# A change to a kernel

A Trainium2 kernel in raw Bass. Each change is traced through the code before it is run; then its result is given, and at the end why.

## The inputs

From the reference program:

~~~python
D_MODEL = 1024
BATCH = 1
SEQ = 256
DEPTH = 1
DEC_BATCH = 8
DEC_SEQ = 4
PAST_LEN = 2048
PAGE_SIZE = 128
LRU_WIDTH = D_MODEL
LRU_HEADS = 16
LRU_HEAD_DIM = LRU_WIDTH // LRU_HEADS
CONV_WIDTH = 4
LRU_C = 8.0
POOL_WIDTH = D_MODEL
POOL_WINDOWS = (2, 4, 8, 16)
POOL_GROUPS = len(POOL_WINDOWS)
POOL_GROUP_DIM = POOL_WIDTH // POOL_GROUPS
POOL_BUF = max(POOL_WINDOWS) - 1
N_EXPERTS = 32
TOP_K = 4
D_EXPERT = D_MODEL
SWIGLU_LIMIT = 7.0
SWIGLU_ALPHA = 1.702
PLE_DIM = 256
EPS = 1e-6
IN_COLS = LRU_WIDTH + POOL_WIDTH + 2 * D_MODEL
kernel_name = "hybrid_rglru_pool_moe_decode_step"
~~~

The reference program's inputs, by name, type and shape:

~~~text
x_prompt: float32 [1, 256, 1024]
x_sample: float32 [8, 4, 1024]
p_prompt: float32 [1, 1, 256, 256]
p_sample: float32 [1, 8, 4, 256]
state_lru_h: float32 [1, 8, 1024]
state_conv: float32 [1, 8, 3, 1024]
state_pool: float32 [1, 8, 15, 1024]
g_mix: float32 [1, 1024]
w_in: float32 [1, 1024, 4096]
conv_w: float32 [1, 4, 1024]
conv_b: float32 [1, 1024]
w_rg_a: float32 [1, 16, 64, 64]
b_rg_a: float32 [1, 1024]
w_rg_x: float32 [1, 16, 64, 64]
b_rg_x: float32 [1, 1024]
lru_lambda: float32 [1, 1024]
pool_w: float32 [1, 4, 256, 256]
pool_scale: float32 [1, 1024]
w_proj_a: float32 [1, 1024, 1024]
w_proj_b: float32 [1, 1024, 1024]
w_out: float32 [1, 1024, 1024]
g_moe: float32 [1, 1024]
w_router: float32 [1, 1024, 32]
b_router: float32 [1, 32]
w_gate_up: float32 [1, 32, 1024, 2048]
b_gate_up: float32 [1, 32, 2048]
w_down: float32 [1, 32, 1024, 1024]
b_down: float32 [1, 32, 1024]
g_ple: float32 [1, 1024]
w_ple_gate: float32 [1, 1024, 1024]
w_ple: float32 [1, 256, 1024]
g_ple_post: float32 [1, 1024]
g_final: float32 [1024]
~~~

## The kernel

This version passes the check below. Parts that the changes do not touch are left out, as marked.

~~~python
from contextlib import ExitStack
import concourse.bass as bass
from concourse import mybir
ALU = mybir.AluOpType
ACT = mybir.ActivationFunctionType
AX = mybir.AxisListType
F32 = mybir.dt.float32
BF16 = mybir.dt.bfloat16
I32 = mybir.dt.int32
U32 = mybir.dt.uint32
P = 128
D = 1024
KC = D // P
# ... lines 14 to 26 left out
NE = 32
TOPK = 4
CAP = 64
PASSES = -(-NTOK // CAP)
NCH = NE * PASSES
LIMIT, ALPHA = 7.0, 1.702
# ... lines 33 to 35 left out
SLOTS = 8
FRONT = [("in", 0, 0), ("in", 2, 1), ("in", 4, 2), ("in", 1, 3), ("in", 3, 4), ("in", 5, 5),
# ... lines 38 to 40 left out
CHUNK = {("gate", 0): (0, 3, 0), ("gate", 1): (0, 3, 1), ("hT", 1): (0, 3, 2),
         ("up", 0): (1, 3, 0), ("up", 1): (1, 3, 1), ("out", 1): (1, 3, 2),
# ... lines 43 to 60 left out
GU_PIECES, PIECES = KC // 2, KC // 2 + 2
# ... lines 62 to 65 left out
BIAS_ROWS = BIAS_PARTS * NE
V_GMIX, V_CW, V_CB, V_BRA, V_BRX, V_LAM, V_PS, V_GMOE, V_GPLE = 0, 8, 40, 48, 56, 64, 72, 80, 88
NVEC = 96
# ... lines 69 to 74 left out
    return next((k for k in range(n) if k not in AHEAD and ring_turn(k) == at), None)
def tail_place(n):
    return MOE_SLOT[(n - EXTRAS) % SLOTS]
def front_pieces():
    uses, turn = [0] * SLOTS, {}
    for w, j, s in FRONT:
        turn[(w, j)] = (s, uses[s])
        uses[s] += 1
    return turn
def z_order():
# ... lines 85 to 90 stand in the diff
def pool_behind(n):
    return n // 6 - 1 if n % 6 == 1 and 6 < n < 30 else None
def plan_psum():
    turns, uses = {}, [0] * 8
    ring, at = [0, 1, 2, 7], [0]
    def take(name, bank=None):
        if bank is None:
            bank = ring[at[0] % 4]
            at[0] += 1
        turns[name] = (bank, uses[bank])
        uses[bank] += 1
    for c in range(KC - 1):
        take(("uT", c), [0, 1, 2, 7, 3, 4, 5][c])
    take("vec0", 6)
    take(("uT", KC - 1), 6)
# ... lines 106 to 109 left out
    for n, c in enumerate(order):
# ... lines 111 to 114 left out
        if gates_behind(n) is not None:
            for i in range(4):
                take(("gate", gates_behind(n), i), 3 + i)
        if pool_behind(n) is not None:
# ... lines 119 to 136 left out
    for i, name in enumerate(late):
        bank = 4 + (i % 4 if name != ("sum", 2) else 0)
        turns[name] = (bank, uses[bank] + 2 * LATE_QUAD * (2 if bank in B_X else 1) + late_uses[bank])
        late_uses[bank] += 1
    return turns, uses, late_uses
# ... lines 142 to 146 left out
    bank, uses, first = CHUNK[kind, s]
# ... lines 148 to 152 left out
def hybrid_layer(nc, x_prompt, x_sample, p_prompt, p_sample, state_lru_h, state_conv, state_pool,
# ... lines 154 to 158 left out
    turns, bank_uses, late_uses = plan_psum()
    ctx = ExitStack()
    with ctx:
        def sb(name, shape, dt=F32):
            return ctx.enter_context(nc.sbuf_tensor(name, shape, dt))
        def sem(name):
            return ctx.enter_context(nc.semaphore(name))
        ps = ctx.enter_context(nc.psum_tensor("ps", [P, 8, 512], F32))
        ring = sb("ring", [P, SLOTS, KC, 512])
# ... lines 168 to 170 left out
        uT, ya, yb, ga, gb = (work[:, i, :].rearrange("p (c t) -> p c t", c=KC) for i in range(5))
        ident = sb("ident", [P, P])
        before = sb("before", [P, P], BF16)
# ... lines 174 to 176 left out
        spare = ring[:, 6:8, :, :].rearrange("p s a b -> p (s a b)")
# ... lines 178 to 185 left out
        vec = sb("vec", [P, NVEC])
# ... lines 187 to 193 left out
        fold = sb("fold", [P, P])
# ... lines 195 to 226 left out
        raw_vec = work[:, 4, 0:P]
# ... lines 228 to 234 left out
        up = flat_w[:, 1536:2048]
# ... lines 236 to 265 left out
        x2T = ring[:, tail_place(4), :, 0:NTOK]
        y_tok = ring[:, tail_place(5), 0:6, :].rearrange("p a b -> p (a b)").rearrange("p (t d) -> p t d", t=TT)
        sig = ring[:, tail_place(6), 0:2, :]
        square_tail = ring[:, tail_place(7), 0:2, :].rearrange("p a b -> p (a b)")
        landed = [sem(f"ring_landed{s}") for s in range(SLOTS)]
        filled = [sem(f"psum_filled{b}") for b in range(8)]
        emptied = [sem(f"psum_emptied{b}") for b in range(8)]
        x_landed = [sem(f"x_landed{t}") for t in range(TT)]
        extra_landed = [sem(f"extra_landed{x}") for x in range(EXTRAS)]
        h_kept = sem("h_kept")
# ... lines 276 to 282 stand in the diff
        consts_set = sem("consts_set")
# ... lines 284 to 290 stand in the diff
        xc_ready = sem("xc_ready")
        decay_ready = sem("decay_ready")
        decay_gated = sem("decay_gated")
        square_ready = sem("square_ready")
        mult_ready = sem("mult_ready")
        h_scanned = sem("h_scanned")
        ya_ready = sem("ya_ready")
        mixed_ready = sem("mixed_ready")
        merged_ready = sem("merged_ready")
        x_back = sem("x_back")
# ... lines 301 to 323 left out
        fold_set = sem("fold_set")
# ... lines 325 to 348 left out
        def quarter(q):
            rows = ring[:, tail_place(q // 2), :, :].rearrange("p a b -> p (a b)").rearrange("p (k c) -> p k c", k=4)
            return rows[:, 2 * (q % 2):2 * (q % 2) + 2, :]
# ... lines 352 to 354 left out
        def whole_piece(q):
            return ring[:, MOE_SLOT[q], :, :].rearrange("p a b -> p (a b)")
        def place(Q, i, q):
            at = STREAM.index((i, q))
# ... lines 359 to 362 left out
        def extra_piece(Q, i, q):
            n = Q * QUAD_PIECES + STREAM.index((i, q)) if isinstance(Q, int) else None
# ... lines 365 to 367 left out
        def wait_expert_piece(eng, Q, i, q):
            extra = extra_piece(Q, i, q)
            if extra is not None:
# ... lines 371 to 375 left out
            rows = whole_piece(s)
            return [rows[:, D * k:D * k + D] for k in range(4)]
# ... lines 378 to 381 left out
        def wait_filled(eng, name):
            bank, turn = turns[name]
            eng.wait_ge(filled[bank], turn + 1)
            return bank
        def wait_read(eng, name):
            bank, turn = turns[name]
# ... lines 388 to 394 left out
        def chunk_filled(eng, kind, m, s):
            bank, turn = chunk_turn(kind, m, s)
            eng.wait_ge(filled[bank], turn + (bank_uses[bank] + 1))
            return bank
# ... lines 399 to 403 left out
        def sums_before(bank, m, late, final=False):
# ... lines 405 to 419 left out
            def __init__(self, eng, s):
                self.eng, self.s, self.n = eng, s, 0
            def __call__(self, ins):
                ins.then_inc(self.s, 1)
                self.n += 1
                return self.n
            def need(self, n):
                self.eng.wait_ge(self.s, n)
            def link(self, ins):
                self.need(self(ins))
# ... lines 430 to 436 stand in the diff
                    else v.rearrange("a k (c p) -> (a k c) p", p=P)
                eng.dma_start(raw_vec[at:at + rows.shape[0], :], rows).then_inc(vec_landed[part], 16)
        block = ctx.enter_context(nc.Block())
        @block.sync
        def _(sp):
            def piece(dst_slot, src):
                return sp.dma_start(ring[:, dst_slot, :, :], src.rearrange("(k p) c -> p k c", p=P))
            def front_piece_used(w, j):
                bank, turn = turns[last_product(w, j)]
                sp.wait_ge(filled[bank], turn + 1)
# ... lines 447 to 457 stand in the diff
                    for kind, wg in enumerate((w_rg_a, w_rg_x)):
                        heads = wg[0].rearrange("(c q) i j -> q i c j", q=2)
                        for q in range(2):
                            at = 64 * (q ^ kind)
                            sp.dma_start(gate_a[64 * q:64 * q + 64, :, at:at + 64], heads[q]) \
                                .then_inc(gates_landed, 16)
                    sp.wait_ge(hist_landed, 16 * 3)
                    sp.dma_start(poolw[:], pool_w[0].rearrange("g (k p) c -> p g k c", p=P)).then_inc(small_landed, 16)
                    sp.dma_start(wrouter[:], w_router[0].rearrange("(k p) e -> p k e", p=P)).then_inc(small_landed, 16)
                    sp.dma_start(brouter[:], b_router[0:1, :].partition_broadcast(P)).then_inc(small_landed, 16)
                if s in holder:
                    front_piece_used(*holder[s])
                piece(s, FRONT_IN[w][:, 512 * j:512 * j + 512]).then_inc(landed[s], 16)
# ... lines 471 to 473 left out
            def piece_used(i, q, quads):
                if q == GU_PIECES - 1 or q == PIECES - 1:
                    chunk_filled(sp, "up" if q < GU_PIECES else "out", quads * 2 + i // 2, i % 2)
                else:
                    sp.wait_ge(piece_used_up[q], quads * 4 + (i + 1))
# ... lines 479 to 482 left out
            def expert_piece(r, q, e):
# ... lines 484 to 488 left out
                sp.dma_start(whole_piece(r), src).then_inc(piece_landed[r], 16)
# ... lines 490 to 494 left out
            def piece_rows(n):
# ... lines 496 to 500 left out
                rows = 4 * P * (q - GU_PIECES)
                return w_down[0, e, rows:rows + 4 * P, :].rearrange("(p k) c -> p (k c)", k=4)
            def extra_rows(n, k, dst):
                sp.dma_start(dst, piece_rows(n)[:, D * k:D * k + dst.shape[1]]).then_inc(extra_landed[AHEAD[n]], 16)
            def extra_pieces():
                sp.wait_ge(bias_cast, BIAS_PARTS)
                sp.wait_ge(merged_ready, KC)
# ... lines 508 to 510 left out
                sp.wait_ge(h_kept, 1)
                extra_rows(SLOTS + 1, 0, flat_w[:, W:W + 2 * D])
            def extra_rest():
                sp.wait_ge(squares[1], TT + 1)
                extra_rows(SLOTS, 2, flat_u[:, 2 * D:3 * D])
                sp.wait_ge(comb_ready, 1)
# ... lines 517 to 529 left out
            wait_filled(sp, ("gate", 3, 3))
            wait_filled(sp, ("pool", PG - 1, 1))
            sp.wait_ge(h_scanned, PG)
            sp.wait_ge(mult_ready, PG)
            wait_read(sp, ("z", 15))
# ... lines 535 to 545 left out
            with sp.Fori(OPENING - 1, QUADS - 2) as quads:
                quad_pieces(quads, quads * 4 + 4)
            sp.wait_ge(passes_ready, 1)
            more = sp.value_load(passes_i[0:1, 1:2], min_val=0, max_val=PASSES - 1)
            with sp.If(more > 0):
                with sp.Fori(0, more) as c:
                    with sp.Fori(0, QUADS) as q4:
                        quad_pieces(c * QUADS + q4 + (QUADS - 2), q4 * 4)
            quad_pieces(more * QUADS + (QUADS - 2), LAST)
            for q in range(4):
                ring_place_used(more * QUADS + (QUADS - 1), q // 2)
                sp.dma_start(quarter(q), w_ple_gate[0][256 * q:256 * q + 256, :]
                             .rearrange("(k p) c -> p k c", p=P)).then_inc(t_landed, 16)
            for t in range(2):
                sp.wait_ge(y_ready, t + 1)
                sp.dma_start(y_prompt[0, P * t:P * t + P, :], y_tok[:, t, :]).then_inc(y_stored, 16)
            sp.wait_ge(y_ready, TT)
            for q in range(QUARTERS):
                sp.dma_start(y_sample.rearrange("b t d -> (b t) d")[:, QW * q:QW * q + QW],
                             y_tok[own_quarter(q), 2, 0:QW]).then_inc(y_stored, 16)
            sp.wait_ge(y_stored, 16 * (2 + QUARTERS))
        @block.gpsimd
        def _(pool):
            nc.gpsimd.memset(ident[:], 0.0).then_inc(pool_step, 1)
            nc.gpsimd.memset(before[:], 1.0).then_inc(pool_step, 1)
            pool.wait_ge(pool_step, 2)
            nc.gpsimd.affine_select(out=ident[:], in_=ident[:], compare_op=ALU.not_equal, fill=1.0, base=0,
                                    pattern=[[-1, P]], channel_multiplier=1).then_inc(consts_set, 1)
            nc.gpsimd.affine_select(out=before[:], in_=before[:], compare_op=ALU.is_gt, fill=0.0, base=0,
                                    pattern=[[1, P]], channel_multiplier=-1).then_inc(consts_set, 1)
            nc.gpsimd.memset(ones[:], 1.0).then_inc(consts_set, 1)
            nc.gpsimd.iota(iota_cap[:], pattern=[[1, CAP]], base=0, channel_multiplier=0,
                           allow_small_or_imprecise_dtypes=True).then_inc(consts_set, 1)
            nc.gpsimd.iota(iota_slot[:], pattern=[[1, CAP]], base=1, channel_multiplier=0,
# ... lines 580 to 587 stand in the diff
                pool.dma_start(dst, src).then_inc(hist_landed, 16)
            pool.wait_ge(mixed_ready, 1)
            pool.dma_start(wple[:], w_ple[0].rearrange("(k p) c -> p k c", p=P)).then_inc(p_landed, 16)
            for t in range(2):
                pool.dma_start(p_tok[t], p_prompt[0, 0, P * t:P * t + P, :]).then_inc(p_landed, 16)
            pool.wait_ge(mixed_ready, PG)
            pool.dma_start(pool_sample[0, :, 0:PB - DS, :], state_pool[0, :, DS:PB, :]).then_inc(state_stored, 16)
            for t in range(2):
                pool.dma_start(x_tok[:, t, :], x_prompt[0, P * t:P * t + P, :]).then_inc(x_back, 16)
            for q in range(QUARTERS):
                pool.dma_start(x_quarters[own_quarter(q), :],
# ... lines 599 to 605 left out
            chunk_filled(pool, "out", 0, 0)
# ... lines 607 to 639 left out
        def _(pe):
            def begin(name):
                bank, turn = turns[name]
                if turn:
                    pe.wait_ge(emptied[bank], turn)
                return bank
            def turn_block(bank, col, src, rows, width=P):
                return pe.transpose(ps[0:width, bank, col:col + rows], src, ident[0:rows, 0:rows])
            def product(name, pairs, out):
                b = begin(name)
                for k, (lhs, rhs) in enumerate(pairs):
                    mm = pe.matmul(out(b), lhs, rhs, start=(k == 0), stop=(k == len(pairs) - 1))
                mm.then_inc(filled[b], 1)
            def wait_piece(w, j):
                s, turn = piece_turn[(w, j)]
                pe.wait_ge(landed[s], 16 * (turn + 1))
                return s
            def channel_block(name, s, c, rhs):
                col = (c % 4) * P
# ... lines 659 to 667 stand in the diff
                            pe.wait_ge(u_scaled, k + 1)
                        mm = pe.matmul(ps[:, b, 0:NTOK], ring[:, s, k, col:col + P], rhs[:, k, :],
                                       start=(k == 0), stop=(k == KC - 1))
                    mm.then_inc(filled[b], 1)
                    return
                product(name, [(ring[:, s, k, col:col + P], rhs[:, k, :]) for k in range(KC)],
                        lambda b: ps[:, b, 0:NTOK])
            def quarter_products(b, ks, rows, weights, merged=False):
                for k in ks:
                    if merged:
                        pe.wait_ge(merged_ready, k + 1)
                    for q in range(QUARTERS):
                        mm = pe.matmul(ps[own_quarter(q), b, 0:QW], rows[k], weights(k, q), start=(k == 0),
                                       stop=(k == len(rows) - 1))
                return mm
            def quarter_sums(g, b):
                return pe.matmul(ps[:, b, 0:1], fold[:], stat[:, g, 0, 2:3], start=True, stop=True)
            def warm(n):
                for _ in range(n):
                    pe.matmul(ps[:, turns["vec0"][0], 384:512], fold[:], fold[:], start=True, stop=True)
            pe.wait_ge(warm_set, 1)
            warm(WARM[0])
            pe.wait_ge(consts_set, 6)
            def turn_input(c, t):
                b = turns[("uT", c)][0]
                mm = turn_block(b, t * P, x_tok[0:ROWS[t], t, c * P:c * P + P], ROWS[t])
                if t == TT - 1:
                    mm.then_inc(filled[b], 1)
            for t in range(TT):
# ... lines 697 to 708 stand in the diff
            def spread_factors():
                pe.wait_ge(rstd_ready, 1)
                b = begin("rstd")
                for t in range(TT):
                    mm = pe.matmul(ps[:, b, t * P:t * P + ROWS[t]],
                                   stat[0:ROWS[t], 0, 3, t:t + 1].to_broadcast([ROWS[t], P]),
                                   ident[0:ROWS[t], 0:ROWS[t]], start=True, stop=True)
                mm.then_inc(filled[b], 1)
            def turn_histories():
                pe.wait_ge(hist_landed, 16 * 3)
                for i in range(3):
                    b = begin(("hist", i))
                    for c in range(3 * i, min(3 * i + 3, KC)):
                        turn_block(b, (c % 3) * HIST, raw_hist[:, c * P:c * P + P], P)
                        mm = turn_block(b, (c % 3) * HIST + P, raw_conv[0:24, c * P:c * P + P], 24)
                    mm.then_inc(filled[b], 1)
            seen = set()
            for n, c in enumerate(z_order()):
                s, _ = piece_turn[("in", c // 4)]
                if c // 4 not in seen and n >= RAW_BLOCKS:
                    wait_piece("in", c // 4)
                    seen.add(c // 4)
                channel_block(("z", c), s, c, rawT if n < RAW_BLOCKS else uT)
# ... lines 732 to 738 stand in the diff
                p, g = gates_behind(n), pool_behind(n)
                if p is not None:
                    if p == 0:
                        pe.wait_ge(gates_landed, 16 * GATE_LOADS)
                    pe.wait_ge(xc_ready, p + 1)
                    for i in range(2):
                        for q in range(2):
                            own = slice(64 * q, 64 * q + 64)
                            product(("gate", p, 2 * i + q), [(gate_a[own, 2 * p + i, :], xc[own, i, :])],
                                    lambda b: ps[:, b, 0:XC_W])
                if g is not None:
# ... lines 750 to 767 left out
            out_weights = [[ring[:, slots[half], k, :] for k in range(KC)] for half in range(2)]
            def turn_residual(t, h):
                wait_read(pe, ("out", h, t))
                b = begin(("xT", t, h))
                for c in range(4 if t < TT - 1 else 2):
                    mm = turn_block(b, c * P, x1[t][:, (4 * h + c) * P:(4 * h + c) * P + P], P)
                mm.then_inc(filled[b], 1)
            logits_bank = begin("logits")
            def router_logits(t):
                M = min(ROWS[t], 64)
                for k in range(KC):
                    if k % 4 == 0 and t < TT - 1 or k == 0:
                        wait_read(pe, ("xT", t, k // 4))
                    for r in range(0, ROWS[t], M):
                        channels = uT[:, k, t * P + r:t * P + r + M] if t != TILES[-1] else xT_last[:, k, r:r + M]
                        mm = pe.matmul(ps[r:r + M, logits_bank, t * NE:t * NE + NE], channels,
                                       wrouter[:, k, :], start=(k == 0), stop=(k == KC - 1))
                mm.then_inc(filled[logits_bank] if t == TILES[-1] else logits_ready, 1)
            def out_block(half, t, ks, b):
# ... lines 787 to 789 left out
                if KC - 1 in ks:
                    mm.then_inc(filled[b], 1)
            def out_half(half, t):
                out_block(half, t, range(KC), begin(("out", half, t)))
            b = begin(("out", 0, 2))
            quarter_products(b, range(KC), out_rows[2],
                             lambda k, q: out_weights[q // 2][k][:, QW * (q % 2):QW * (q % 2) + QW], merged=True) \
                .then_inc(filled[b], 1)
# ... lines 798 to 801 left out
            b = begin(("sum", 1))
            quarter_sums(1, b).then_inc(filled[b], 1)
# ... lines 804 to 809 left out
            b = begin(("out", 1, 1))
# ... lines 811 to 819 left out
            ranks = begin("rank_ahead")
            tile_ranks(ranks, 2, [])
            tile_ranks(ranks, 0, [2]).then_inc(filled[ranks], 1)
# ... lines 823 to 835 left out
            inputs_ahead = begin(("xg", "ahead"))
# ... lines 837 to 839 left out
            gather_ahead(range(1, 4)).then_inc(filled[inputs_ahead], 1)
            pe.wait_ge(member_ready, 3)
            b = begin("rank")
# ... lines 843 to 846 left out
            mm.then_inc(filled[b], 1)
            def turn_state(i, src):
                for h in range(2):
                    b = begin(("state", i, h))
                    for c in range(4):
                        mm = turn_block(b, c * P, src[:, 4 * h + c, :], P, DB + 1 if i == 2 else TAIL)
                    mm.then_inc(filled[b], 1)
            def turn_tails():
# ... lines 855 to 858 left out
                for t in range(TT):
                    b = begin(("pT", t))
                    for k in range(2):
                        mm = turn_block(b, k * P, p_tok[t][:, k * P:k * P + P], ROWS[t])
                    mm.then_inc(filled[b], 1)
            def embed():
# ... lines 865 to 867 left out
                b = begin(("spread", 2))
# ... lines 869 to 871 left out
                mm.then_inc(filled[b], 1)
                for h in range(2):
                    b = begin(("spread", h))
                    pe.matmul(ps[:, b, :], iota_slot[0:1, 0:1].to_broadcast([1, P]),
                              g_post_row[:, 512 * h:512 * h + 512], start=True, stop=True).then_inc(filled[b], 1)
                for t, h in HALVES:
                    rows = [pT[:, k, tok(t)] for k in range(2)]
                    if t < TT - 1:
                        product(("ple", t, h), [(rows[k], wple[:, k, tile_columns(t, h)]) for k in range(2)],
                                lambda b: ps[:, b, :])
                    else:
                        b = begin(("ple", t, h))
                        quarter_products(b, range(2), rows, lambda k, q: wple[:, k, QW * q:QW * q + QW]) \
                            .then_inc(filled[b], 1)
            def half(g):
                return slice(g * CAP, g * CAP + CAP)
            def gather(m, h, late):
# ... lines 889 to 895 left out
                mm.then_inc(filled[b], 1)
            def turn_hidden(m, s):
# ... lines 898 to 901 left out
                mm.then_inc(filled[b], 1)
            h_fours = up.rearrange("p (c k) -> p k c", k=4)
# ... lines 904 to 910 left out
            def gather_last_tile(c0):
                b = begin(("xg", c0))
                for c in range(c0, c0 + 2):
                    mm = gather_block(b, c, TILES[-1], True, True)
                mm.then_inc(filled[b], 1)
            def gather_rest():
                b = begin(("xg", 4))
# ... lines 918 to 920 left out
                mm.then_inc(filled[b], 1)
            def weigh_gate_up(Q, i, m, late):
                first = isinstance(m, int) and m == 0
                for k in range(KC):
# ... lines 925 to 936 left out
                    for kind, at in (("gate", 0), ("up", 1)):
# ... lines 938 to 942 left out
                        if k == KC - 1:
                            mm.then_inc(filled[b], 1)
                    if k % 2 == 1 and k < KC - 1:
                        mm.then_inc(piece_used_up[q], 1)
            def weigh_down(Q, i, j):
# ... lines 948 to 954 left out
                mm.then_inc(piece_used_up[GU_PIECES] if j == 0 else filled[b], 1)
            def add_pair(m, late, final=False):
# ... lines 957 to 959 left out
                for t, h in HALVES[-1:] + HALVES[:-1]:
# ... lines 961 to 968 left out
                    mm.then_inc(filled[bank], 1)
            def begin_gate_up(m, s):
                pe.wait_ge(pick_gu_ready, m * 2 + (s + 1))
                begin_sums("gate", m, s, pick_gu[:, s, :], 0)
                begin_sums("up", m, s, pick_gu[:, s, :], D)
# ... lines 974 to 977 left out
            def turn_pair_weights(m):
# ... lines 979 to 982 left out
                mm.then_inc(filled[B_S], 1)
            def quad(Q, late, embeds=False, last=False):
                for j in range(2):
# ... lines 986 to 994 left out
                    if embeds and j == 1:
                        pe.wait_ge(squares[2], TT)
                        b = begin(("sum", 2))
                        quarter_sums(2, b).then_inc(filled[b], 1)
# ... lines 999 to 1038 left out
            for t, h in HALVES[-1:] + HALVES[:-1]:
# ... lines 1040 to 1042 left out
                for c in range(4 if t < TT - 1 else 2):
                    mm = turn_block(b, c * P, x2[t][:, (4 * h + c) * P:(4 * h + c) * P + P], P)
# ... lines 1045 to 1058 left out
                                       start=(k == 0), stop=(k == KC - 1))
                    mm.then_inc(t_filled[b], 1)
            wait_tail_read(pe, ("x2T", 2, 0))
            b = begin_tail(("pg", 2, 0))
            quarter_products(b, range(KC), [x2T[:, k, tok(2)] for k in range(KC)],
                             lambda k, q: gate_rows(k, q // 2)[:, QW * (q % 2):QW * (q % 2) + QW]) \
                .then_inc(t_filled[b], 1)
            pe.wait_ge(squares[4], TT)
            b = begin_tail(("sum", 4))
            quarter_sums(4, b).then_inc(t_filled[b], 1)
        @block.scalar
# ... lines 1070 to 1075 stand in the diff
            def tile_squares(g, t, src, scratch):
                n = D if t < TT - 1 else QW
                nc.scalar.activation(scratch[:, 0:n], src[:, 0:n], ACT.Square, accum_out=stat[:, g, 0, t:t + 1]) \
                    .then_inc(squares[g], 1)
            act.wait_ge(stat_set, 1)
            nc.scalar.activation(root_spare[:, 0:1], stat[:, 0, 2, 0:1], ACT.Sqrt)
            for t in range(TT):
                act.wait_ge(x_landed[t], 16)
                square_sums(0, t, x_tok[0:ROWS[t], t, :], u_tok[:, t, :])
            act.wait_ge(means[0], 1)
            nc.scalar.activation(stat[:, 0, 2, :], stat[:, 0, 1, :], ACT.Sqrt).then_inc(roots[0], 1)
# ... lines 1087 to 1090 left out
            def z_block(name, buf, pad, hist, tail_buf):
# ... lines 1092 to 1094 left out
                if name[1] in z_order()[:RAW_BLOCKS]:
                    i = z_order().index(name[1])
                    act.wait_ge(z_scaled, i + 1)
                    z = z_raw[:, i, :]
                nc.scalar.copy(main, z[:, 0:SEQ])
                nc.scalar.copy(samples[:, :, pad:], z[:, SEQ:NTOK].rearrange("p (b t) -> p b t", b=DB))
                nc.scalar.copy(samples[:, :, 0:pad], hist.rearrange("p (b t) -> p b t", b=DB))
                nc.scalar.copy(tail_buf, z[:, NTOK - TAIL:NTOK]).then_inc(emptied[b], 1)
            def z_lru(p, i):
                c = 2 * p + i
                z_block(("z", c), xa[:, p % 2, i * XA_W:(i + 1) * XA_W], CONV - 1, hist_conv[:, c, :],
                        tail_a[:, c, :])
            def z_pool(p, i):
# ... lines 1108 to 1114 stand in the diff
                    for i in range(2):
                        c = 2 * p + i
                        for q in range(2):
                            b = wait_filled(act, ("gate", p, 2 * i + q))
                            own = slice(64 * q, 64 * q + 64)
                            src = own if kind == 0 else slice(64 - 64 * q, 128 - 64 * q)
                            ins = nc.scalar.activation(dst[own, i, :], ps[src, b, 0:XC_W], ACT.Sigmoid,
                                                       bias=vec[own, bias + c:bias + c + 1])
                            if kind == 0:
# ... lines 1124 to 1129 stand in the diff
                    act.wait_ge(decay_gated, 4 * p + 2 * i + 2)
                    nc.scalar.activation(a_[:, i, :], r_[:, i, :], ACT.Exp,
                                         scale=lam[:, 6, 2 * p + i:2 * p + i + 1])
                for i in range(2):
                    last = nc.scalar.activation(r_[:, i, :], r_[:, i, :], ACT.Tanh,
                                                scale=lam[:, 7, 2 * p + i:2 * p + i + 1])
                last.then_inc(decay_ready, 1)
            def lru_mult(p):
                act.wait_ge(square_ready, p + 1)
                nc.scalar.activation(r_.rearrange("p c w -> p (c w)"), xa[:, p % 2, 0:2 * XC_W], ACT.Sqrt) \
# ... lines 1140 to 1147 left out
            def pool_out(g):
                for e in range(2):
                    b = wait_filled(act, ("pool", g, e))
                    c = 2 * g + e
                    nc.scalar.activation(yb[:, c, :], ps[:, b, 0:NTOK], ACT.Identity,
                                         scale=vec[:, V_PS + c:V_PS + c + 1]).then_inc(emptied[b], 1)
            def z_gate(c):
                b = wait_filled(act, ("z", c))
                dst = ga[:, c - 16, :] if c < 24 else gb[:, c - 24, :]
                nc.scalar.activation(dst, ps[:, b, 0:NTOK], ACT.Sigmoid).then_inc(emptied[b], 1)
# ... lines 1158 to 1175 stand in the diff
            pool_out(3)
            lru_out(3)
            for c in range(26, 32):
                z_gate(c)
            act.wait_ge(bias_landed, 16 * 2 * BIAS_PARTS)
            wait_filled(act, ("b", KC - 1))
            for i in range(BIAS_PARTS):
                rows = BIAS_ROWS - NE * i
                if i:
                    act.wait_ge(bias_rest, i)
                nc.scalar.copy(bias_parts[0:rows, :], bias[0:rows, :]).then_inc(bias_cast, 1)
# ... lines 1187 to 1190 left out
            def keep_channels(t, h):
                b = wait_filled(act, ("xT", t, h))
                if t == TT - 1:
                    nc.scalar.copy(uT[:, :, tok(t)].rearrange("p (q j) s -> p q j s", j=2),
# ... lines 1195 to 1197 left out
                dst = uT[:, :, tok(t)] if t != TILES[-1] else xT_last
# ... lines 1199 to 1243 left out
            def keep_hidden(m, s):
                b = chunk_filled(act, "hT", m, s)
# ... lines 1246 to 1290 left out
            def keep_output(m, s, share=False):
                b = chunk_filled(act, "out", m, s)
                rows = o_pair[CAP * s:CAP * s + CAP, :]
                if share:
                    nc.scalar.copy(rows[:, 0:512], ps[0:CAP, b, :]).then_inc(o_half, 1)
                    return
                nc.scalar.copy(rows[:, 0:512], ps[0:CAP, b, :])
                nc.scalar.copy(rows[:, 512:1024], ps[CAP:2 * CAP, b, :]).then_inc(emptied[b], 1)
            def quad(Q, begins=False, embeds=False, ends=False):
                for j in range(2):
# ... lines 1301 to 1312 left out
                    act.wait_ge(filled[B_S], m * 2 + (bank_uses[B_S] + 1))
# ... lines 1314 to 1361 left out
        def _(dve):
            step = Chain(dve, dve_step)
            V = nc.vector
            V.memset(fold[:], 1.0).then_inc(warm_set, 1)
            V.memset(stat[:], 1.0).then_inc(stat_set, 1)
            V.memset(topf[:], -1.0)
            V.memset(wts[:], 1.0)
            for k in range(PB):
                V.memset(inv_count[:, k:k + 1], 1.0 / (k + 1))
            step.link(V.memset(xa[:].rearrange("p b (c w) -> p (b c) w", c=2)[:, :, 0:CONV - 1], 0.0))
            def mean(g, rows, cols):
# ... lines 1373 to 1379 stand in the diff
                V.tensor_scalar(rawT[:, c, :], ps[:, b, 0:NTOK], vec[:, V_GMIX + c:V_GMIX + c + 1], None, ALU.mult) \
                    .then_inc(emptied[b], 1)
                if c == 1:
                    dve.wait_ge(squares[0], TT)
                    mean(0, P, slice(0, TT))
                if c == 3:
                    dve.wait_ge(roots[0], 1)
                    V.reciprocal(stat[:, 0, 3, :], stat[:, 0, 2, :]).then_inc(rstd_ready, 1)
            dve.wait_ge(consts_set, 6)
            def scale_raw_block(n):
                b = wait_filled(dve, ("z", z_order()[n]))
                V.tensor_tensor(z_raw[:, n, :], ps[:, b, 0:NTOK], rstd_row, ALU.mult).then_inc(z_scaled, 1)
            wait_read(dve, "rstd")
            scale_raw_block(0)
            for c in range(KC):
                wait_read(dve, ("uT", c))
                V.tensor_tensor(uT[:, c, :], rawT[:, c, :], rstd_row, ALU.mult).then_inc(u_scaled, 1)
            for n in range(1, RAW_BLOCKS):
# ... lines 1398 to 1404 stand in the diff
                V.tensor_copy(expert_col[rows, 0:NE], ident[rows, rows])
                V.tensor_copy(expert_col[rows, NE:NE + 1], ident[rows, NE * i:NE * i + 1])
            for c in range(3):
                b = wait_filled(dve, ("hist", c))
                V.tensor_copy(hist[:, 3 * c:min(3 * c + 3, KC), :],
                              ps[:, b, 0:(min(3 * c + 3, KC) - 3 * c) * HIST].rearrange("p (c w) -> p c w", w=HIST)) \
                    .then_inc(emptied[b], 1)
            lm = vec[:, V_LAM:V_LAM + KC]
            L = [lam[:, k, :] for k in range(12)]
            step.link(V.tensor_scalar(L[0], lm, -1.0, None, ALU.mult))
# ... lines 1415 to 1429 left out
            def conv(p):
# ... lines 1431 to 1435 left out
                for k in range(CONV):
                    for i in range(2):
                        c = 2 * p + i
                        src = xa[:, p % 2, i * XA_W + k:i * XA_W + k + XC_W]
                        w = vec[:, V_CW + k * KC + c:V_CW + k * KC + c + 1]
                        if k == 0:
                            ins = V.tensor_scalar(xc[:, i, :], src, w, vec[:, V_CB + c:V_CB + c + 1],
# ... lines 1443 to 1501 left out
            V.tensor_tensor(wrouter[:], wrouter[:], vec[:, V_GMOE:V_GMOE + KC].unsqueeze(2).to_broadcast([P, KC, NE]),
                            ALU.mult).then_inc(router_scaled, 1)
            dve.wait_ge(mixed_ready, PG)
            step.link(V.tensor_tensor(fold[:, 0:32], ident[:, 0:32], ident[:, 32:64], ALU.add))
            step.link(V.tensor_tensor(fold[:, 0:32], fold[:, 0:32], ident[:, 64:96], ALU.add))
            step.link(V.tensor_tensor(fold[:, 0:32], fold[:, 0:32], ident[:, 96:128], ALU.add))
            for q in range(1, QUARTERS):
                last = V.tensor_copy(fold[:, own_quarter(q)], fold[:, 0:32])
# ... lines 1510 to 1517 left out
            for c in range(KC):
# ... lines 1519 to 1523 left out
                if c in (1, 3):
                    i = (c + 1) // 2
                    rows = BIAS_ROWS - NE * i
                    dve.wait_ge(bias_cast, i)
                    V.tensor_tensor(bias[0:rows, :], bias[0:rows, :], bias_parts[0:rows, :], ALU.subtract) \
                        .then_inc(bias_rest, 1)
            dve.wait_ge(x_back, 16 * (2 + QUARTERS))
            def turned(bank, t, h, at):
                if t == TT - 1:
                    return V.tensor_tensor(x2T[:, :, tok(t)].rearrange("p (q j) s -> p q j s", j=2),
                                           ps[:, bank, 0:2 * P].rearrange("p (j q s) -> p q j s", j=2, q=QUARTERS),
                                           vec[:, at:at + KC].rearrange("p (q j) -> p q j", j=2).unsqueeze(3)
                                           .to_broadcast([P, QUARTERS, 2, 32]), ALU.mult)
                return V.tensor_tensor(x2T[:, 4 * h:4 * h + 4, tok(t)], ps[:, bank, :].rearrange("p (c t) -> p c t", c=4),
                                       vec[:, at + 4 * h:at + 4 * h + 4].unsqueeze(2).to_broadcast([P, 4, P]), ALU.mult)
# ... lines 1539 to 1564 left out
            def choose(t, at):
                R = ROWS[t]
                b = turns["logits"][0]
# ... lines 1568 to 1618 left out
            slots_of("rank_ahead", slice(0, TT, 2)).then_inc(emptied[turns["rank_ahead"][0]], 1)
# ... lines 1620 to 1633 left out
            b = turns["rank"][0]
            dve.wait_ge(gain_landed, 16)
            wait_read(dve, ("xg", "ahead"))
            for c0 in (0, 2):
                inputs = wait_filled(dve, ("xg", c0))
                for c in (c0, c0 + 1):
# ... lines 1640 to 1669 left out
            def gathered(m, late):
                for h, b in enumerate(B_X):
                    dve.wait_ge(filled[b], inputs_gathered(b, m, late))
# ... lines 1673 to 1676 left out
            def add_pair(m, late, final=False):
                for t, h in HALVES[-1:] + HALVES[:-1]:
                    bank = pair_bank(t, h)
                    dve.wait_ge(filled[bank], sums_before(bank, m, late, final) + 1)
# ... lines 1681 to 1683 left out
                        .then_inc(emptied[bank], 1)
            def scale_embedding():
                for h in (2, 0, 1):
                    wait_read(dve, ("spread", h))
                dve.wait_ge(roots[2], 1)
                step.link(V.reciprocal(stat[:, 2, 3, :], stat[:, 2, 2, :]))
                for t in range(TT):
                    n, gains = (D, g_post) if t < TT - 1 else (QW, g_post_q)
                    step(V.scalar_tensor_tensor(out=ple[:, t, 0:n], in0=ple[:, t, 0:n], scalar=stat[:, 2, 3, t:t + 1],
                                                in1=gains, op0=ALU.mult, op1=ALU.mult))
# ... lines 1694 to 1703 stand in the diff
                    .then_inc(hidden_ready, 1)
            def quad(Q, e0, late, embeds=False, ends=False):
                for j in range(2):
                    m, n, e = Q * 2 + j, Q * 4 + 2 * j, e0 + 2 * j
                    first, final = isinstance(m, int) and m == 0, ends and j == 1
                    if not first:
                        chunk_filled(dve, "out", m - 1, 1)
                    pick_expert(pick_gu[:, 1, :], e + 1, scaled=True).then_inc(pick_gu_ready, 1)
                    for s in range(2):
                        pick_expert(pick_d[:, s, :], e + s, scaled=True).then_inc(pick_d_ready, 1)
# ... lines 1714 to 1755 left out
            b = chunk_filled(dve, "out", more * PAIRS + (PAIRS - 1), 1)
# ... lines 1757 to 1805 left out
~~~

## The check

Each version is built for the chip and then run in the instruction-level simulator with its race detector on. The run must end, and the outputs must be finite and agree with the reference within bounds. A version can fail by a data race, a semaphore race, a deadlock, NaN or inf, wrong values, a read of memory that it has not written, or a refusal by the build. The simulator fills memory that was never written with NaN and refuses most reads of bytes that still belong to an earlier tile. The race detector takes semaphore waits and drains, with what follows from them, as order. Queue order serves between TensorE's matmuls and transposes, except in the row-tile case below; on another engine it does not order a compute instruction's write after an earlier compute instruction's read, whatever the distance. It also counts as data races, when nothing orders them, two engines on one PSUM bank and 32-partition quadrant, reads included; two matmuls from different row tiles of one tiling mode into one bank and quadrant; and two Pool instructions in which different Q7 cores both read or both write the same 16 partitions, the cores being counted from each operand's start partition. A wait on an engine's compute instruction covers its earlier compute instructions. Most reads of SBUF or PSUM bytes last written under another tensor's name are refused, padding included.

## Change 1, to the kernel above

~~~diff
--- before.py
+++ after.py
@@ -85,6 +85,7 @@
     out = []
     for p in range(4):
         out += [2 * p, 2 * p + 1, 8 + 2 * p, 9 + 2 * p, 16 + 2 * p, 17 + 2 * p]
+    out.insert(2, out.pop(out.index(2)))
     return out + list(range(24, 32))
 def gates_behind(n):
     return n // 6 if n % 6 == 5 and n < 24 else None
@@ -276,7 +277,7 @@
         comb_ready = sem("comb_ready")
         piece_landed = [sem(f"piece_landed{i}") for i in range(SLOTS)]
         piece_used_up = [sem(f"piece_used_up{q}") for q in range(PIECES)]
-        vec_landed = [sem(f"vec_landed{i}") for i in range(2)]
+        vec_landed = [sem(f"vec_landed{i}") for i in range(3)]
         hist_landed = sem("hist_landed")
         gates_landed = sem("gates_landed")
         small_landed = sem("small_landed")
@@ -284,7 +285,7 @@
         lam_abs = sem("lam_abs")
         lam_exp = sem("lam_exp")
         rstd_ready = sem("rstd_ready")
-        first_landed = sem("first_half_landed")
+        first_landed = [sem(f"first_quarter_landed{h}") for h in range(2)]
         u_scaled = sem("u_scaled")
         warm_set = sem("warm_set")
         z_scaled = sem("z_scaled")
@@ -430,7 +431,7 @@
         FRONT_IN = {"in": w_in[0], "a": w_proj_a[0], "b": w_proj_b[0], "out": w_out[0]}
         vectors = [(V_GMIX, g_mix), (V_CW, conv_w), (V_CB, conv_b), (V_BRA, b_rg_a), (V_BRX, b_rg_x),
                    (V_LAM, lru_lambda), (V_PS, pool_scale), (V_GMOE, g_moe), (V_GPLE, g_ple)]
-        shares = [vectors[:5], vectors[5:]]
+        shares = [vectors[:1], vectors[1:5], vectors[5:]]
         def load_vectors(eng, part):
             for at, v in shares[part]:
                 rows = v.rearrange("a (c p) -> (a c) p", p=P) if v is not conv_w \
@@ -447,11 +448,12 @@
             for t in range(2):
                 sp.dma_start(x_tok[:, t, :], x_prompt[0, P * t:P * t + P, :]).then_inc(x_landed[t], 16)
             sp.dma_start(x_tok[0:32, 2, :], x_sample.rearrange("b t d -> (b t) d")).then_inc(x_landed[2], 16)
-            def half_piece(c0):
-                rows = FRONT_IN["in"][:, c0:c0 + 256].rearrange("(k p) c -> p k c", p=P)
-                return sp.dma_start(ring[:, FRONT[0][2], :, c0:c0 + 256], rows)
-            half_piece(0).then_inc(first_landed, 16)
-            half_piece(256).then_inc(landed[FRONT[0][2]], 16)
+            def first_piece(k0, k1, c0):
+                rows = FRONT_IN["in"][P * k0:P * k1, c0:c0 + 256].rearrange("(k p) c -> p k c", p=P)
+                return sp.dma_start(ring[:, FRONT[0][2], k0:k1, c0:c0 + 256], rows)
+            first_piece(0, KC // 2, 0).then_inc(first_landed[0], 16)
+            first_piece(KC // 2, KC, 0).then_inc(first_landed[1], 16)
+            first_piece(0, KC, 256).then_inc(landed[FRONT[0][2]], 16)
             holder = {FRONT[0][2]: FRONT[0][:2]}
             for w, j, s in FRONT[1:]:
                 if (w, j) == ("in", 1):
@@ -580,8 +582,8 @@
                            allow_small_or_imprecise_dtypes=True).then_inc(consts_set, 1)
             nc.gpsimd.iota(iota_pass[:], pattern=[[CAP, PASSES]], base=0, channel_multiplier=0,
                            allow_small_or_imprecise_dtypes=True).then_inc(consts_set, 1)
-            load_vectors(pool, 1)
-            pool.wait_ge(first_landed, 16)
+            load_vectors(pool, 2)
+            pool.wait_ge(first_landed[1], 16)
             for dst, src in ((raw_hist[0:DB * PB, :], state_pool[0].rearrange("b t d -> (b t) d")),
                              (raw_hist[DB * PB:P, :], state_lru_h[0]),
                              (raw_conv[0:DB * (CONV - 1), :], state_conv[0].rearrange("b t d -> (b t) d"))):
@@ -659,9 +661,9 @@
                 if name in (("z", z_order()[0]), ("z", z_order()[RAW_BLOCKS])):
                     raw = name == ("z", z_order()[0])
                     b = begin(name)
-                    if raw:
-                        pe.wait_ge(first_landed, 16)
                     for k in range(KC):
+                        if raw and k % 4 == 0:
+                            pe.wait_ge(first_landed[k // 4], 16)
                         if raw:
                             wait_read(pe, ("uT", k))
                         else:
@@ -697,12 +699,12 @@
                 pe.wait_ge(x_landed[t], 16)
                 for c in range(KC - 1):
                     turn_input(c, t)
+                if t == 0:
+                    pe.wait_ge(vec_landed[0], 16 * len(shares[0]))
+                    b = begin("vec0")
+                    turn_block(b, 0, raw_vec[0:V_CW, :], V_CW).then_inc(filled[b], 1)
                 if t < TT - 1:
                     warm(WARM[1 + t])
-                if t == 1:
-                    pe.wait_ge(vec_landed[0], 16 * len(shares[0]))
-                    b = begin("vec0")
-                    turn_block(b, 0, raw_vec[0:V_LAM, :], V_LAM).then_inc(filled[b], 1)
             begin(("uT", KC - 1))
             for t in range(TT):
                 turn_input(KC - 1, t)
@@ -732,7 +734,8 @@
                 if n == 0:
                     spread_factors()
                 if n == HIST_BEHIND:
-                    pe.wait_ge(vec_landed[1], 16 * len(shares[1]))
+                    for part in (1, 2):
+                        pe.wait_ge(vec_landed[part], 16 * len(shares[part]))
                     b = begin("vec1")
                     turn_block(b, 0, raw_vec[0:NVEC, :], NVEC).then_inc(filled[b], 1)
                     turn_histories()
@@ -1070,6 +1073,7 @@
         def _(act):
             step = Chain(act, act_step)
             load_vectors(act, 0)
+            load_vectors(act, 1)
             def square_sums(g, t, src, scratch):
                 nc.scalar.activation(scratch[0:ROWS[t], :], src, ACT.Square,
                                      accum_out=stat[0:ROWS[t], g, 0, t:t + 1]).then_inc(squares[g], 1)
@@ -1108,7 +1112,7 @@
                 c = 2 * p + i
                 act.wait_ge(mixed_ready, p) if p else act.wait_ge(pads_set, 1)
                 z_block(("z", 8 + c), xb[:, i, :], PB, hist_pool[:, c, :], tail_b[:, c, :])
-            def lru_gates(p):
+            def lru_gates(p, between=None):
                 if p:
                     act.wait_ge(h_scanned, p)
                 for kind, dst, bias in ((0, r_, V_BRA), (1, i_, V_BRX)):
@@ -1124,6 +1128,8 @@
                                 ins.then_inc(decay_gated, 1)
                             else:
                                 ins.then_inc(emptied[b], 1)
+                if between is not None:
+                    z_gate(between)
                 if p == 0:
                     act.wait_ge(lam_set, 1)
                 for i in range(2):
@@ -1158,18 +1164,22 @@
             for i in range(3):
                 wait_read(act, ("hist", i))
             for p in range(4):
-                z_lru(p, 0)
+                if p != 1:
+                    z_lru(p, 0)
                 if p:
                     lru_mult(p - 1)
                 z_lru(p, 1)
+                if p == 0:
+                    z_lru(1, 0)
                 if p:
                     pool_out(p - 1)
                     lru_out(p - 1)
                 z_pool(p, 0)
                 z_pool(p, 1)
                 z_gate(16 + 2 * p)
-                z_gate(17 + 2 * p)
-                lru_gates(p)
+                if p:
+                    z_gate(17 + 2 * p)
+                lru_gates(p, None if p else 17)
             z_gate(24)
             lru_mult(3)
             z_gate(25)
@@ -1373,7 +1383,7 @@
                 V.tensor_scalar(stat[0:rows, g, 1, cols], stat[0:rows, g, 0, cols], 1.0 / D, EPS,
                                 ALU.mult, ALU.add).then_inc(means[g], 1)
             b = wait_filled(dve, "vec0")
-            V.tensor_copy(vec[:, 0:V_LAM], ps[:, b, 0:V_LAM]).then_inc(emptied[b], 1)
+            V.tensor_copy(vec[:, 0:V_CW], ps[:, b, 0:V_CW]).then_inc(emptied[b], 1)
             wait_read(dve, "vec0")
             for c in range(KC):
                 b = wait_filled(dve, ("uT", c))
@@ -1398,7 +1408,7 @@
                 scale_raw_block(n)
             V.memset(xb[:, :, 0:PB], 0.0).then_inc(pads_set, 1)
             b = wait_filled(dve, "vec1")
-            V.tensor_copy(vec[:, V_LAM:NVEC], ps[:, b, V_LAM:NVEC]).then_inc(emptied[b], 1)
+            V.tensor_copy(vec[:, V_CW:NVEC], ps[:, b, V_CW:NVEC]).then_inc(emptied[b], 1)
             wait_read(dve, "vec1")
             for i in range(BIAS_PARTS):
                 rows = slice(NE * i, NE * i + NE)
@@ -1694,10 +1704,10 @@
             def swiglu(m, s):
                 b = chunk_filled(dve, "gate", m, s)
                 V.tensor_scalar(gate, ps[:, b, :], LIMIT, None, ALU.min).then_inc(emptied[b], 1)
+                b = chunk_filled(dve, "up", m, s)
+                V.tensor_scalar(up, ps[:, b, :], LIMIT, -LIMIT, ALU.min, ALU.max).then_inc(emptied[b], 1)
                 dve.wait_ge(sig_ready, m * 2 + (s + 1))
                 V.tensor_tensor(gate, gate, sg, ALU.mult).then_inc(swish_ready, 1)
-                b = chunk_filled(dve, "up", m, s)
-                V.tensor_scalar(up, ps[:, b, :], LIMIT, -LIMIT, ALU.min, ALU.max).then_inc(emptied[b], 1)
                 dve.wait_ge(swish_ready, m * 2 + (s + 1))
                 chunk_read(dve, "up", m, s)
                 V.scalar_tensor_tensor(out=up, in0=up, scalar=1.0, in1=gate, op0=ALU.add, op1=ALU.mult) \
~~~

### Trace

1. The diff, hunk by hunk.
- `z_order`: channel 2 moves to position 2; PSUM turns of the `("z", c)` names.
- `vec_landed` has three semaphores; `first_landed` becomes two.
- `shares`: 1, 4 and 4 vectors, all into `raw_vec`.
- SP: the first 256 columns of `w_in` land as k 0:4 and k 4:8 of ring slot 0.
- Pool: loads share 2, waits `first_landed[1]`.
- PE: per-half waits in the first z block; the `vec0` transpose moves to t == 0, before `warm`, and covers 8 rows; `vec1` waits on shares 1 and 2.
- ACT: loads share 1; `lru_gates` gains `between`; `z_lru(1, 0)` moves into p == 0; `z_gate(17)` moves inside `lru_gates(0)`.
- DVE: `vec` copies split at `V_CW` = 8 instead of `V_LAM` = 64; `swiglu` clamps `up` before the `sig_ready` wait.

2. The new order. Before: 0, 1, 8, 9, 16, 17, 2, 3, 10, ... Channel 2 sits at index 6; after pop and insert: 0, 1, 2, 8, 9, 16, 17, 3, 10, 11, 18, 19, 4, ... From n = 7 on nothing moves. `gates_behind(5)` = 0 still, so the four gate products of p = 0 come after n = 5 (channel 16) and before n = 6 (channel 17). `pool_behind` first fires at n = 7, unchanged.

3. Do the weights of channel 2 land before PE reads them? Channel 2 has `col = (c % 4) * P` = 256, so it reads `ring[:, 0, k, 256:384]`, written by `first_piece(0, KC, 256)`, which signals `landed[FRONT[0][2]]`. PE waits for it only through `if c // 4 not in seen and n >= RAW_BLOCKS: wait_piece("in", c // 4)`. Before the change channel 2 was at n = 6 and got that wait. Now it is at n = 2, so it is covered only if `RAW_BLOCKS` is at most 2. The value of `RAW_BLOCKS` is left out. The printed lines bound it loosely: the first landing was 256 columns, exactly channels 0 and 1, and raw blocks get no `wait_piece`, so in the passing order a raw n = 2 (channel 8, piece `("in", 2)`) would have read slot 1 with no landing wait at all. That gives `RAW_BLOCKS` at most 2. At n = 2, `0 not in seen` holds (or it was met at n = 1), PE waits `landed[0] >= 16`, and the read is ordered. Channel 8 at n = 3 then waits for its own piece.

4. The special block `z_order()[RAW_BLOCKS]` is named by position, so it is still the first block on `uT` and still waits `u_scaled >= k + 1` for each k. Later blocks follow those sequencer waits.

5. Split first piece. At n = 0, k = 0 waits `first_landed[0] >= 16` (rows 0:512), k = 4 waits `first_landed[1] >= 16` (rows 512:1024). Each semaphore has one DMA, so 16 means a full landing. Channel 1 (columns 128:256, all k) is issued after both waits. Pool's wait on `first_landed[1]` precedes loads into `raw_hist` and `raw_conv`, which do not read the ring piece; it is pacing.

6. Vectors. `g_mix` gives 8 rows, `raw_vec[0:8]`, one DMA, wait 16. Share 1 is conv_w (rows 8:40), conv_b, b_rg_a, b_rg_x up to row 64: four DMAs, wait 64, the full count. Share 2 covers rows 64:96, wait 64. `vec1` reads rows 0:96 after all three waits, the `vec_landed[0]` wait being earlier on PE.

7. Bank 6, held by `vec0`, is also the target of `warm`: `pe.matmul(ps[:, turns["vec0"][0], 384:512], fold[:], fold[:], ...)`. It writes all 128 partitions, so all four quadrants. PE's new sequence:
- t = 0: seven `turn_input`, then the `vec0` transpose with `.then_inc(filled[b], 1)` (filled[6] = 1), then `warm(WARM[1])`.
- t = 1: seven `turn_input`, then `warm(WARM[2])`, since TT = 3 gives `t < TT - 1`.
- After the loop: `begin(("uT", KC - 1))` waits `emptied[6] >= 1`.

Before the change both warm calls came ahead of the transpose at t == 1, and the next PE access to bank 6 was behind the `emptied[6]` wait.

8. Is DVE's read of bank 6 kept apart from those warm matmuls? DVE runs `b = wait_filled(dve, "vec0")`, met as soon as the transpose completes, then `V.tensor_copy(vec[:, 0:V_CW], ps[:, b, 0:V_CW])` on partitions 0:128. That wait covers the transpose and earlier PE work, not the later `warm`. On PE, `warm` has no wait of its own; between the transpose and `warm(WARM[2])` the only wait is `x_landed[1]`, a DMA semaphore that says nothing of DVE. The columns are disjoint (0:8 against 384:512), but the Trainium skill, PSUM — Partial Sum Buffer, states that two engines on one bank and quadrant collide even at different addresses, and that guards go by bank and quadrant. The values of `WARM` are left out; the conflict exists when `WARM[1]` or `WARM[2]` is above zero, and the printed calls exist to issue such matmuls. This is a PE write against a DVE read with no order either way.

9. Later readers of `vec[:, 8:64]`, now filled from `vec1`. DVE's `conv` follows `wait_read(dve, "vec1")`. ACT's bias reads in `lru_gates` follow `wait_read(act, ("hist", i))`, and DVE's hist copies come after the `vec1` copy, so that wait covers it. The `rawT` scaling reads columns 0:8 only, inside `vec0`.

10. Deadlock from the new order? ACT now reads 0, 1, 2, 8, 9, 16, the gates of p = 0, 17, then at p = 1 channel 3, 10, 11, 18, 19. PE writes 0, 1, 2, 8, 9, 16, gates, 17, 3. The two agree. Gate products need `xc_ready >= 1`, from `conv(0)`, which needs only channels 0 and 1. `z_lru(1, 0)` writes into `xa[:, 1, 0:XA_W]`, the first z block to go into that half. The waits of `conv` on PSUM turns are left out.

11. `swiglu`. The clamp writes `up` after `chunk_filled(dve, "up", m, s)` only; the `sig_ready` wait no longer precedes it. `up` is also read as `h_fours` by `turn_hidden`. Whether the filled "up" turn covers PE's previous read depends on the order inside `quad`, which is left out. A cycle would need PE's "up" products to wait on `swish_ready`; `weigh_gate_up` fills gate and up in the same k loop, so none shows.

12. Weighing. Steps 3 to 6, 9 and 10 close on printed waits. Step 8 does not close: the `vec0` copy and the warm matmuls share bank 6 unordered, on every schedule for a detector that goes by waits, and it comes in the opening of the kernel, ahead of anything in `swiglu`. The forecast is a PSUM bank conflict reported as a data race, subject to the warm counts being nonzero.

Verdict before the run: it fails with a data race (chance of passing: 14 in 100).

### Result

The version failed with a data race.

~~~text
PsumBankConflict: PSUM bank conflict (core 0): DVE READ(ps) and the earlier PE WRITE(ps) both use PSUM bank 6, partitions 0-31, and nothing orders them: the earlier instruction is PE instruction #26 and engine DVE is only synchronized with PE instructions through #16.
Prior Instruction I-926 :  PE Matmult out=[dt.float32@ps_set+3456:[[4096, 128], [1, 128]]] in=[dt.float32@fold_set:[[128, 128], [1, 128]], dt.float32@fold_set:[[128, 128], [1, 128]]] start_tensor_calc=True stop_tensor_calc=True tile_size=(128, 128) tile_position=(0, 0) 
Current Instruction I-5946 : DVE TensorCopy wait:S[psum_filled6]>=1 out=[dt.float32@vec_set:[[96, 128], [1, 8]]] in=[dt.float32@ps_set+3072:[[4096, 128], [1, 8]]]  update:S[psum_emptied6]++1
~~~

## Trying a fix

Step 8 found it: DVE's `vec0` copy reads bank 6, synchronized with PE only through #16, while PE #26 is a `warm` matmul at ps+3456, bank 6 column 384. The repair must separate them; the bank of `("uT", KC - 2)` keeps the early transpose without a wait.

~~~diff
--- before.py
+++ after.py
@@ -685,7 +685,7 @@
             def quarter_sums(g, b):
                 return pe.matmul(ps[:, b, 0:1], fold[:], stat[:, g, 0, 2:3], start=True, stop=True)
-            def warm(n):
+            def warm(n, b=turns["vec0"][0]):
                 for _ in range(n):
-                    pe.matmul(ps[:, turns["vec0"][0], 384:512], fold[:], fold[:], start=True, stop=True)
+                    pe.matmul(ps[:, b, 384:512], fold[:], fold[:], start=True, stop=True)
             pe.wait_ge(warm_set, 1)
             warm(WARM[0])
@@ -705,5 +705,5 @@
                     turn_block(b, 0, raw_vec[0:V_CW, :], V_CW).then_inc(filled[b], 1)
                 if t < TT - 1:
-                    warm(WARM[1 + t])
+                    warm(WARM[1 + t], turns[("uT", KC - 2)][0])
             begin(("uT", KC - 1))
             for t in range(TT):
~~~

Both loop calls of `warm` now write bank 5, columns 384:512. Its input transposes end at column 288, and DVE reads it only after `filled[5]`, signalled at t == 2 behind both calls. `WARM[0]` stays in bank 6 ahead of the transpose. No semaphore count changes. The main risk is a hidden second fault: the earlier `up` clamp in `swiglu` may overtake PE's reads of `h_fours`, whose order rests on left-out lines. Chance of passing: 77 in 100.

The patched version passed the check.

The run confirms that moving both loop calls of `warm` to bank 5 clears the conflict, and the feared `up` fault in `swiglu` did not show; the patched version was not run on a chip. It cures the fault: DVE's read of bank 5 comes behind the warm matmuls through `filled[5]`. It adds no wait and gives up no part of the change.

## Why change 1 failed

The rule, stated both by the message and by the Trainium skill, PSUM — Partial Sum Buffer: two engines on one bank and quadrant need an order, even at disjoint columns. Before the change the printed calls of `warm`, which run three times in all, preceded the `vec0` transpose, so DVE's wait for `filled[6]` covered them, and the next printed PE write to bank 6 followed `begin(("uT", KC - 1))`.

By that page a chip is harmed whenever the two accesses overlap in time: a collision error and likely wrong `g_mix` values (not run).

The trace in hindsight. Steps 7 and 8 decided it, and both hold. The condition on `WARM`, whose values are left out, is settled: a warm matmul follows the transpose. Step 3 inferred `RAW_BLOCKS` at most 2, step 9 relied on the unprinted body of `wait_read`, and step 10 assumed what `conv(0)` waits for, so step 12's claim that these close on printed waits holds only in part. The patched version keeps the reordered z blocks, `z_lru(1, 0)` and the new `swiglu` order, so the doubts of steps 3, 10 and 11 are settled for the simulator only. The trace named no second fault for certain, and none showed.

To carry over. When a matmul or transpose that signals a PSUM bank as filled moves earlier on PE, list every PE write to that bank and quadrant that now follows the signal, warm-up matmuls into unused columns included. Check that each is ordered against the reader: either the write waits for the reader's release, or the reader waits for a signal that comes behind the write. A write that needs neither can go to another bank whose reader already waits behind it, as in the fix.
